# A change to a kernel

A Trainium2 kernel in raw Bass. Each change is traced through the code before it is run; then its result is given, and at the end why.

## The inputs

From the reference program:

~~~python
D_MODEL = 2048
BATCH = 1
SEQ = 256
DEPTH = 2
D_MIX = D_MODEL
D_POOL = D_MIX // 2
POOL_WINDOWS = (2, 4, 8, 16)
N_POOL_GROUPS = len(POOL_WINDOWS)
POOL_C = D_POOL // N_POOL_GROUPS
N_HEADS = 8
NOPE_DIM = 128
ROPE_DIM = 64
V_DIM = 128
D_ATT = N_HEADS * V_DIM
Q_LORA = D_MODEL // 4
KV_LORA = D_MODEL // 4
ROPE_THETA = 10000.0
Q_BLOCK = 128
D_IN = D_POOL + Q_LORA + KV_LORA + ROPE_DIM
D_FF = 5632
CONV_W = 3
PLE_DIM = 256
EPS = 1e-6
kernel_name = 'hybrid_pool_mla_convffn_ple'
_drawn_inputs = setup_inputs
def setup_inputs(seed: int = 0) -> dict:
    key = jax.random.key(seed)
    ks = jax.random.split(key, 24)
    f32 = jnp.float32
    def nrm(k, shape, fan_in):
        return jax.random.normal(k, shape, f32) * (fan_in ** -0.5)
    def gain(k, shape):
        return 1.0 + 0.02 * jax.random.normal(k, shape, f32)
    return {
        'x': jax.random.normal(ks[0], (BATCH, SEQ, D_MODEL), f32),
        'p': jax.random.normal(ks[1], (DEPTH, BATCH, SEQ, PLE_DIM), f32),
        'positions': jnp.broadcast_to(jnp.arange(SEQ, dtype=jnp.int32), (BATCH, SEQ)),
        'norm_mix_g': gain(ks[2], (DEPTH, D_MODEL)),
        'w_in': nrm(ks[3], (DEPTH, D_MODEL, D_IN), D_MODEL),
        'pool_w': nrm(ks[4], (DEPTH, N_POOL_GROUPS, POOL_C, POOL_C), POOL_C),
        'pool_scale': gain(ks[5], (DEPTH, D_POOL)),
        'q_norm_g': gain(ks[6], (DEPTH, Q_LORA)),
        'w_uq': nrm(ks[7], (DEPTH, Q_LORA, N_HEADS * (NOPE_DIM + ROPE_DIM)), Q_LORA),
        'kv_norm_g': gain(ks[8], (DEPTH, KV_LORA)),
        'w_ukv': nrm(ks[9], (DEPTH, KV_LORA, N_HEADS * (NOPE_DIM + V_DIM)), KV_LORA),
        'w_out': nrm(ks[10], (DEPTH, D_MIX, D_MODEL), D_MIX),
        'norm_ffn_g': gain(ks[11], (DEPTH, D_MODEL)),
        'w_up': nrm(ks[12], (DEPTH, D_MODEL, 2 * D_FF), D_MODEL),
        'conv_w': nrm(ks[13], (DEPTH, CONV_W, D_FF), CONV_W),
        'conv_b': 0.01 * jax.random.normal(ks[14], (DEPTH, D_FF), f32),
        'w_down': nrm(ks[15], (DEPTH, D_FF, D_MODEL), D_FF),
        'norm_ple_g': gain(ks[16], (DEPTH, D_MODEL)),
        'w_ple': nrm(ks[17], (DEPTH, PLE_DIM, D_MODEL), PLE_DIM),
        'w_ple_gate': nrm(ks[18], (DEPTH, D_MODEL, D_MODEL), D_MODEL),
        'final_norm_g': gain(ks[19], (D_MODEL,)),
    }
def setup_inputs(seed=0):
    import zlib
    import numpy as np
    out = dict(_drawn_inputs(seed))
    spreads = {}
    factors = {'norm_mix_g': 3.844,
     'pool_scale': 3.944,
     'q_norm_g': 8.0,
     'kv_norm_g': 8.0,
     'norm_ffn_g': 3.499,
     'conv_b': 8.0,
     'norm_ple_g': 8.0,
     'final_norm_g': 2.917}
    for name, (base, spread) in spreads.items():
        noise = np.random.default_rng([zlib.crc32(name.encode()), seed]).standard_normal(out[name].shape)
        drawn = base * np.exp(spread * noise) if base else spread * noise
        out[name] = __import__('jax').numpy.asarray(drawn.astype(out[name].dtype))
    for name, factor in factors.items():
        out[name] = (out[name] * factor).astype(out[name].dtype)
    return out
~~~

## The kernel

This version passes the check below. Parts that the changes do not touch are left out, as marked.

~~~python
from contextlib import ExitStack
import numpy as np
import concourse.bass as bass
from concourse import mybir
P = 128
F32 = mybir.dt.float32
F32R = mybir.dt.float32r
I32 = mybir.dt.int32
ACT = mybir.ActivationFunctionType
ALU = mybir.AluOpType
POOL_WINDOWS = (2, 4, 8, 16)
HEADS, NOPE, ROPE, VDIM = 8, 128, 64, 128
# ... lines 13 to 22 left out
BLK = 512
# ... lines 24 to 33 left out
def layer_plan(d_model, d_ff):
# ... lines 35 to 39 left out
    for name, n in (("cq", per_block), ("ckr", 6), ("pool", 2 * per_block), ("uq", 3),
                    ("ukv", 4), ("poolw", 1), ("out", n_blk * per_block), ("ffn", units * 3 * per_block),
# ... lines 42 to 45 left out
    for name, n in (("cq", 1), ("ckv", 1), ("kr", 1), ("pool", 2), ("qrope", 1), ("qnope", 2), ("knope", 2),
                    ("v", 2), ("poolw", 2), ("out", n_blk), ("ffn", 2 + ACC_UNIT * (units - 1) + n_blk),
# ... lines 48 to 51 left out
    for name, n in (("mix", kt // 2), ("cq", 2), ("kr", 1), ("ckv", 2), ("diff", 4), ("qrope", 2),
                    ("heads", 3 * HEADS), ("ffn_norm", kt // 2), ("rows", ROWS_JOBS), ("ffn", 4 + JOB_UNIT * (units - 1)),
# ... lines 54 to 71 left out
    for name, ends in (("out", (11, 15, 23, 31)), ("ffn", (7, 7)),
                       ("ple", (1, 1, 9, 17, 19, 19, 27, 35))):
        for i, m in enumerate(ends):
# ... lines 75 to 91 left out
def build(nc, x, p, positions, norm_mix_g, w_in, pool_w, pool_scale, q_norm_g, w_uq, kv_norm_g, w_ukv,
# ... lines 93 to 111 left out
    M_UNIT = 2 * CH["ffn"] + 4 * (KT // 4)
    M_DOWN = M_UNIT + (UNITS - 1) * UNIT_HALVES
    SCALE = float(NOPE + ROPE) ** -0.5
# ... lines 115 to 120 left out
    assert BLOCKS % 2 == 0 and JOBS % T_BANKS == 0 and JB["ffn"] % T_BANKS == 0 and BL["ffn"] % 2 == 0
    JS, JT, JY = head_jobs(JB["heads"])
    LAST = plan["last"]
    FFN_JOBS = JB["p"] - JB["ffn"]
    POOL_JOBS = 4
    TURNS = JOBS - POOL_JOBS - (ROWS_JOBS - 1) - FFN_JOBS - (P_JOBS - 1)
    def turned(l, job):
        n = job
        for name, skipped in (("diff", POOL_JOBS), ("rows", ROWS_JOBS - 1), ("ffn", FFN_JOBS), ("p", P_JOBS - 1)):
# ... lines 130 to 133 left out
    POOL_S = 3 * KT
    FKT = D_FF // P
    TAP = [POOL_S + PKT + t * FKT for t in range(3)]
# ... lines 137 to 141 left out
    with ExitStack() as ctx:
        def sb(name, shape, dt=F32, scope=ctx):
            return scope.enter_context(nc.sbuf_tensor(name, shape, dt))
        def sem(name):
            return ctx.enter_context(nc.semaphore(name))
# ... lines 147 to 149 left out
        rstd = {n: rstds[:, i, :] for i, n in enumerate(("mix", "q", "kv", "ffn", "ple", "final"))}
# ... lines 151 to 248 left out
        t_done = sem("t_done")
        x_landed = [sem(f"x_landed{i}") for i in range(N_BLK)]
        mix_landed = sem("mix_landed")
        rows_landed = sem("rows_landed")
        conv_landed = sem("conv_landed")
        lat_landed = sem("lat_landed")
        pos_landed = sem("pos_landed")
        p_landed = sem("p_landed")
        fin_landed = sem("fin_landed")
        stored = sem("stored")
        pool_setup = sem("pool_setup")
        dve_setup = sem("dve_setup")
        act_setup = sem("act_setup")
        prm_t = sem("prm_t")
        prm_ready = sem("prm_ready")
        h_ready = sem("h_ready")
        sq_done = sem("sq_done")
        sq_lat_done = sem("sq_lat_done")
        rstd_step = sem("rstd_step")
        rstd_done = sem("rstd_done")
        lat_norm = sem("lat_norm")
        hT_hi = sem("hT_hi")
        lat_hi = sem("lat_hi")
        kr_out = sem("kr_out")
        kr_step = sem("kr_step")
        kr_hi = sem("kr_hi")
        u_lo = sem("u_lo")
        win_step = sem("win_step")
        diff_done = sem("diff_done")
        diff_hi = sem("diff_hi")
        diff_lo = sem("diff_lo")
        qr_step = sem("qr_step")
        qr_hi = sem("qr_hi")
        qk_hi = sem("qk_hi")
        v_hi = sem("v_hi")
        ypool_hi = sem("ypool_hi")
        s_ready = sem("s_ready")
        e_done = sem("e_done")
        p_rec = sem("p_rec")
        p_norm = sem("p_norm")
        s_sum = sem("s_sum")
        pt_hi = sem("pt_hi")
        y_hi = sem("y_hi")
        rows_wide = sem("rows_wide")
        rows_done = sem("rows_done")
        gate_step = sem("gate_step")
        up_done = sem("up_done")
        gate_lo = sem("gate_lo")
        up_lo = sem("up_lo")
        conv_step = sem("conv_step")
# ... lines 299 to 305 stand in the diff
        g_hi = sem("g_hi")
        g_lo = sem("g_lo")
        p_hi = sem("p_hi")
        ple_step = sem("ple_step")
        fin_done = sem("fin_done")
        fin_gained = sem("fin_gained")
        fin_wide = sem("fin_wide")
        fin_step = sem("fin_step")
        fin_last = sem("fin_last")
        first_rows = sem("first_rows")
        h_part = sem("h_part")
        corners_zero = sem("corners_zero")
        corner_folded = sem("corner_folded")
        h_kept = sem("h_kept")
        s_step = sem("s_step")
        s_split_hi = sem("s_split_hi")
        s_split_lo = sem("s_split_lo")
        t_made = sem("t_made")
        staged = sem("staged")
        added = sem("added")
        stage_free = sem("stage_free")
        stage_seen = sem("stage_seen")
        sums = ((corner_b[:, 0], corner_b[:, 1], corner_b[:, 2], corner_b[:, 3]),
                (corner_3[:, 0], corner_3[:, 1], corner_3[:, 2], corner_4[:, :]))
        LAT_Q, LAT_KV = 0, LKT
        DIFF = 2 * LKT
        Q_T, K_T = 0, HEADS
        HJ = KT // 2
        SQ = N_BLK - 1
        STEPS = 4 + 2 + 2 + 4 + 5
        WIN_STEPS = 1 + 2 * (2 + 1) + sum(w.bit_length() for w in POOL_WINDOWS)
        def half_of(m):
            return m % HALF_SLOTS
        def span(m):
            i = m // 2 - CH["ckr"]
            n = LATE[i % len(LATE)] // 2 * LW if 0 <= i < 2 * len(LATE) else HALF
            return (m % 2) * n, n
        def block_ready(eng, l, b):
            eng.wait_ge(w_used, l * HALVES + (HALF_SLOTS + LAST[b] + 1))
        def halves_used(eng, l, m, w=None):
            base = l * HALVES if w is None else l * HALVES + w * UNIT_HALVES
            eng.wait_ge(w_used, base + (HALF_SLOTS + m + 1))
        def chunk_of(m):
            return m // 2 if m < M_DOWN else (m - EXTRA) // 2
        B11, B21, B22, T1, T3, T4, T2 = range(CORNERS)
        FORM_AT = 8
        BANKS_FIRST = ((3, 0), (1,), (2,))
        T_ORDER = (T1, T3, T2, T4)
        TAKEN = (B11, T1, T3, T2, T4)[0:TAKES]
        KEPT = (B21, B22, T4)[0:KEEPS]
# ... lines 356 to 513 left out
        def _(pool):
# ... lines 515 to 522 left out
            for i, value in enumerate((1.0 / D, 1.0 / LORA, EPS, -0.5, 0.5)):
# ... lines 524 to 544 left out
                pool.dma_start(prm_all[:, 0:L, c0:c0 + LKT], g.rearrange("l (p k) -> p l k", k=LKT)).then_inc(
                    lat_landed, 16)
            def factor(done, src, dst, n_terms, step0, halved=False):
                k = 0
                pool.wait_ge(rstd_done, done + 1)
                if src.shape[-1] == N_BLK and len(src.shape) == 3:
                    pool.tensor_tensor(part[:, :, :], src[:, :, 0:2], src[:, :, 2:4], ALU.add).then_inc(rstd_step, 1)
                    pool.wait_ge(rstd_step, step0 + 1)
                    pool.tensor_tensor(mean[:, :], part[:, :, 0], part[:, :, 1], ALU.add).then_inc(rstd_step, 1)
                    pool.wait_ge(rstd_step, step0 + 2)
                    k, src = 2, mean[:, :]
                pool.tensor_tensor(mean[:, :], src, consts[:, n_terms, :], ALU.mult).then_inc(rstd_step, 1)
                pool.wait_ge(rstd_step, step0 + k + 1)
                pool.tensor_tensor(mean[:, :], mean[:, :], consts[:, C_EPS, :], ALU.add).then_inc(rstd_step, 1)
                pool.wait_ge(rstd_step, step0 + k + 2)
                ins = pool.tensor_tensor(dst[:, :], mean[:, :], consts[:, C_POWER, :], ALU.pow)
                if halved:
                    ins.then_inc(rstd_step, 1)
                    pool.wait_ge(rstd_step, step0 + k + 3)
                    ins = pool.tensor_tensor(dst[:, :], dst[:, :], consts[:, C_HALF, :], ALU.mult)
                ins.then_inc(rstd_done, 1)
            p_v = p.rearrange("l o (t p) n -> l p (o t) n", p=P)
            pool.sem_inc(rstd_done, 1)
            pool.sem_inc(stage_free, 2)
            for l in range(L):
                pool.wait_ge(sq_done, TT * (3 * N_BLK * l + SQ + 2))
                factor(5 * l + 0, sumsq[:, :, :], rstd["mix"], C_D, STEPS * l)
                pool.wait_ge(sq_lat_done, 2 * TT * l + TT)
                factor(5 * l + 1, sumsq_lat[:, 0, :], rstd["q"], C_LORA, STEPS * l + 4)
                pool.wait_ge(sq_lat_done, 2 * TT * l + 2 * TT)
                factor(5 * l + 2, sumsq_lat[:, 1, :], rstd["kv"], C_LORA, STEPS * l + 6)
                pool.wait_ge(sq_done, TT * (3 * N_BLK * l + SQ + N_BLK + 2))
                factor(5 * l + 3, sumsq[:, :, :], rstd["ffn"], C_D, STEPS * l + 8)
                block_ready(pool, l, BL["ffn"])
                pool.dma_start(p_tok[:, :, :], p_v[bass.ds(l, 1)].rearrange("l p t n -> p (l t) n")).then_inc(
                    p_landed, 16)
                pool.memset(corner_b[:, :, :], 0.0).then_inc(corners_zero, 1)
                pool.memset(corner_3[:, :, :], 0.0).then_inc(corners_zero, 1)
                pool.memset(corner_4[:, :], 0.0).then_inc(corners_zero, 1)
                pool.wait_ge(corners_zero, 3 * l + 3)
                def products_added(v, second):
                    p1, p7, p6, p5 = sums[second]
                    for i, dst in enumerate((p1, p5, p7, p6)):
                        pool.wait_ge(staged, taken(l, v, second, i + 1))
                        pool.sem_inc(stage_seen, 1)
                        pool.dma_start(dst, stage[:, second, i, :], accum_op=ALU.add).then_inc(added, 16)
                    pool.wait_ge(added, 16 * TAKES * phases(l, v, second))
                    pool.sem_inc(stage_free, 1)
                with pool.Fori(1, UNITS - 1) as u:
                    products_added(u - 1, 0)
# ... lines 595 to 604 stand in the diff
            pool.wait_ge(h_ready, 3 * N_BLK * L)
            pool.dma_start(fin_g[:, :], final_norm_g.rearrange("(o n) -> o n", o=1).broadcast_to([P, D])).then_inc(
                fin_landed, 16)
            pool.wait_ge(fin_landed, 16)
            for j in range(N_BLK - 1):
                pool.wait_ge(h_ready, 3 * N_BLK * L + 1 + j)
                cols = slice(j * BLK, (j + 1) * BLK)
                pool.tensor_tensor(h_g[:, :, cols], h[:, :, cols],
                                   fin_g[:, cols].unsqueeze(1).broadcast_to([P, TT, BLK]), ALU.mult).then_inc(
                                       fin_gained, 1)
            pool.wait_ge(rstd_done, 5 * L + 1)
            pool.wait_ge(sq_done, TT * (3 * N_BLK * L + SQ + 1))
            k = STEPS * L
            for dst, a, b, op in ((part[:, :, 0], sumsq[:, :, 0], sumsq[:, :, 1], ALU.add),
                                  (part[:, :, 1], part[:, :, 0], sumsq[:, :, 2], ALU.add),
                                  (part[:, :, 0], part[:, :, 1], consts[:, C_D, :], ALU.mult),
                                  (part[:, :, 1], part[:, :, 0], consts[:, C_EPS, :], ALU.add)):
                pool.tensor_tensor(dst, a, b, op).then_inc(rstd_step, 1)
                k += 1
                pool.wait_ge(rstd_step, k)
            for t in range(TT):
                pool.wait_ge(fin_step, t + 1)
                pool.tensor_tensor(rstd["final"][:, t:t + 1], mean[:, t:t + 1], consts[:, C_POWER, t:t + 1],
                                   ALU.pow).then_inc(rstd_done, 1)
        @block.scalar
        def _(act):
            copy = nc.scalar.activation
            act.sem_inc(staged, TAKES)
            act.dma_start(rows_g[0:KT], norm_mix_g.rearrange("l (k p) -> k l p", p=P)).then_inc(mix_landed, 16)
            act.dma_start(h[:, :, 0:S], x_v[:, :, 0:S]).then_inc(x_landed[0], 16)
            act.dma_start(h[:, :, S:BLK], x_v[:, :, S:BLK]).then_inc(x_rest, 16)
            def split(l, m):
                c = chunk_of(m)
                if m % HALVES == 0:
                    act.wait_ge(first_landed, l * 16 + (m // HALVES * 16 + 16))
                elif l == 0 and m == 2:
                    act.wait_ge(second_landed, 16)
                else:
                    act.wait_ge(raw_landed[c % RAW_SLOTS],
                                l * (CHUNKS // RAW_SLOTS * 16) + (c // RAW_SLOTS * 16 + 16))
                act.wait_ge(w_used, l * HALVES + m + 1)
                at, n = span(m)
                copy(w_hi[:, half_of(m), 0:n], raw[:, c % RAW_SLOTS, at:at + n], ACT.Copy).then_inc(hi_done, 1)
            def steps(l, a, b):
                for m in range(a, b):
                    if l * HALVES + m + AHEAD < L * HALVES:
                        split(l, m + AHEAD)
            act.sem_inc(sq_done, TT)
            def gained(l, job, dst, kt, gain, done):
                act.wait_ge(t_ready, turned(l, job))
                for i in range(2):
                    ins = copy(dst[0][:, kt + i, :], tps[:, job % T_BANKS, i * S:(i + 1) * S], ACT.Copy,
                               scale=scalar_of(gain + i))
# ... lines 658 to 662 left out
            copy(w_hi[:, 0, 0:BLK], raw[:, 0, 0:BLK], ACT.Copy).then_inc(quarter_hi, 1)
# ... lines 664 to 666 left out
            copy(w_hi[:, 0, BLK:HALF], raw[:, 0, BLK:HALF], ACT.Copy).then_inc(hi_done, 1)
# ... lines 668 to 688 left out
            def last_tanh(l, t):
# ... lines 690 to 695 left out
                copy(sg[:, 1, t, :], acc[b % 2][:, t, :], ACT.Tanh, scale=rstd["ple"][:, t:t + 1]).then_inc(
                    acc_free[b % 2], 1)
            def whole(l, b, bank, dst, done):
                copy(dst, acc[b % 2][:, bank, :], ACT.Copy).then_inc(done, 1)
            for l in range(L):
# ... lines 701 to 725 left out
                def latent(i):
                    b = BL["cq"] + 2 * i
                    block_ready(act, l, b)
                    if i == 0:
                        act.wait_ge(rstd_done, 5 * l + 2)
                        for t in range(TT):
                            copy(lat[:, i, t, :], acc[b % 2][:, t, :], ACT.Copy,
                                 scale=rstd["mix"][:, t:t + 1]).then_inc(acc_free[b % 2], 1)
                    else:
                        for t in range(TT):
                            copy(kr_in[:, t, :], acc[b % 2][:, t, KVR:LW], ACT.Copy,
                                 scale=rstd["mix"][:, t:t + 1]).then_inc(kr_out, 1)
                        for t in range(TT):
                            copy(lat[:, i, t, LW:LORA], acc[b % 2][:, t, 0:KVR], ACT.Copy,
                                 scale=rstd["mix"][:, t:t + 1]).then_inc(acc_free[b % 2], 1)
# ... lines 741 to 755 left out
                for t in range(TT):
                    copy(lat[:, 1, t, 0:LW], acc[b % 2][:, t, 0:LW], ACT.Copy,
                         scale=rstd["mix"][:, t:t + 1]).then_inc(acc_free[b % 2], 1)
# ... lines 759 to 765 left out
                copy(k_hi[:, :], bank, ACT.Copy).then_inc(kr_hi, 1)
# ... lines 767 to 769 left out
                def pooled(i):
                    u = u_pool[i][:, :, PAD:PAD + S]
                    if i == 0:
                        for k in range(2):
                            b = BL["pool"] + k
                            block_ready(act, l, b)
                            copy(u[:, 2 * k:2 * k + 2, :], acc[b % 2][:, :, S:2 * S], ACT.Copy).then_inc(u_lo, 1)
                    else:
                        halves_used(act, l, 2 * CH["pool"] + 15)
                        copy(u[:, 0:3, :], tps[:, 1:4, S:2 * S], ACT.Copy).then_inc(u_lo, 1)
                        copy(u[:, 3, :], tps[:, 0, S:2 * S], ACT.Copy).then_inc(u_lo, 1)
                def diffs(i, k):
                    act.wait_ge(diff_done, 4 * l + 2 * i + k + 1)
                    kt = DIFF + 4 * i + 2 * k
                    copy(xb[0][:, kt:kt + 2, :], u_pool[i][:, 2 * k:2 * k + 2, PAD:PAD + S], ACT.Copy).then_inc(
# ... lines 785 to 792 left out
                def qk(b, kt, number=None):
# ... lines 794 to 797 left out
                    for k in range(2):
                        copy(xa[0][:, kt + 2 * k:kt + 2 * k + 2, :], acc[b % 2][:, k, :].rearrange(
                            "p (a b) -> p a b", b=S), ACT.Copy).then_inc(qk_hi, 1)
# ... lines 801 to 807 left out
                for i in range(2):
# ... lines 809 to 811 left out
                    copy(q_both[0:ROPE, 2 * i:2 * i + 2, 0, :], pair[0:ROPE], ACT.Copy)
                    copy(q_both[ROPE:P, 2 * i:2 * i + 2, 1, :], pair[ROPE:P], ACT.Copy).then_inc(qr_hi, 1)
# ... lines 814 to 827 left out
                def pool_rows(n):
                    b = BL["poolw"] + n
                    block_ready(act, l, b)
                    for k in range(4):
                        kt = 4 * n + k
                        copy(xb[0][:, kt, :], acc[b % 2][:, k // 2, (k % 2) * S:(k % 2 + 1) * S], ACT.Copy,
                             scale=scalar_of(POOL_S + kt)).then_inc(ypool_hi, 1)
                for i in range(HEADS + 2):
# ... lines 836 to 839 left out
                    if i >= 2:
                        act.wait_ge(t_ready, turned(l, JY[i - 2]))
                        copy(xb[0][:, PKT + i - 2, :], tps[:, JY[i - 2] % T_BANKS, 0:S], ACT.Copy).then_inc(y_hi, 1)
                    if 1 <= i <= HEADS:
                        act.wait_ge(t_ready, turned(l, JT[i - 1]))
                        copy(pt[0][:, :], tps[:, JT[i - 1] % T_BANKS, 0:3 * P], ACT.Copy).then_inc(pt_hi, 1)
                    if i < HEADS:
                        act.wait_ge(s_ready, HEADS * l + i + 1)
                        copy(prob[:, i % 2, 0:P], prob[:, i % 2, 0:P], ACT.Exp, bias=nmx[:, i % 2, 0:1],
                             scale=SCALE, accum_out=psums[:, i % 2, 0:1])
                        copy(prob[:, i % 2, P:3 * P], prob[:, i % 2, P:3 * P], ACT.Exp, bias=nmx[:, i % 2, 1:2],
                             scale=SCALE, accum_out=psums[:, i % 2, 1:2]).then_inc(e_done, 1)
                    if i == 1:
                        pool_rows(1)
                        steps(l, 50, 51)
                    elif 1 < i <= HEADS:
                        steps(l, 49 + i, 50 + i)
                def norm_job(job0, i, dst, gain):
                    gained(l, job0 + i, dst, 2 * i, gain + 2 * i, hT_hi)
                def out_job(j):
                    for i in (2 * j, 2 * j + 1):
                        norm_job(JB["ffn_norm"], i, xa, G_FFN)
                steps(l, 59, 66)
                squares(l, 0, 1)
                out_job(0)
                steps(l, 66, 70)
                squares(l, 1, 2)
                out_job(1)
                steps(l, 70, 78)
                squares(l, 2, 3)
                out_job(2)
                steps(l, 78, 86)
                squares(l, 3, 4)
                out_job(3)
                def split_u(v, n):
                    at, half = raw_half(n)
                    c = CH["ffn"] + 2 * (KT // 4) + at
                    m = M_UNIT + n
                    act.wait_ge(raw_landed[c % RAW_SLOTS], l * (CHUNKS // RAW_SLOTS * 16)
                                + v * (UNIT_CHUNKS // RAW_SLOTS * 16) + (c // RAW_SLOTS * 16 + 16))
                    if form_of(n) in T_ORDER:
                        act.wait_ge(t_made, made(l, v, n // PHASE, T_ORDER.index(form_of(n)) + 1))
                    act.wait_ge(w_used, l * HALVES + v * UNIT_HALVES + (m + 1))
                    copy(w_hi[:, half_of(m), :], raw[:, c % RAW_SLOTS, half * HALF:(half + 1) * HALF],
                         ACT.Copy).then_inc(hi_done, 1)
                def gate_low(used):
                    for k in range(2):
                        used()
                        copy(gate_f[:, 2 * k:2 * k + 2, :], acc[k][:, :, S:2 * S], ACT.Copy).then_inc(gate_lo, 1)
                def silu(u):
                    act.wait_ge(conv_done, UNITS * l + u + 1)
                    copy(gate_f[:, :, :], conv[:, :, :], ACT.Silu).then_inc(silu_done, 1)
                def up_low(u, used):
# ... lines 893 to 898 stand in the diff
                        copy(conv[:, ft, :], gate_f[:, ft, :], ACT.Identity,
                             bias=prm[:, bass.ds(4 * u + (BIAS + ft), 1)],
                             scale=prm[:, bass.ds(4 * u + (TAP[2] + ft), 1)]).then_inc(tap_done, 1)
                def first_unit():
                    m0 = 2 * CH["ffn"]
                    steps(l, m0 + 2, m0 + 9)
                    gate_low(lambda: block_ready(act, l, BL["ffn"]))
                    steps(l, m0 + 9, m0 + 11)
                    tap_2(0)
                    steps(l, m0 + 11, m0 + 13)
                    silu(0)
                    steps(l, m0 + 13, m0 + 17)
                def unit(u, v, ends):
                    def go(a, b):
                        for n in range(a, b):
                            split_u(v, n + AHEAD)
                    def take(second, k, bank, scale=1.0):
                        halves_used(act, l, M_UNIT + PHASE * second + FORM_AT + k, v)
                        if k == B11:
                            act.wait_ge(stage_free, phases(l, v, second))
                        copy(stage[:, second, TAKEN.index(k), :], bank, ACT.Copy, scale=scale).then_inc(staged, 1)
                    up_low(u - 1, lambda: halves_used(act, l, M_UNIT - 1, v))
                    go(1, 3)
                    act.wait_ge(g_done, UNITS * l + u)
                    copy(gt[0][:, :, :], conv[:, :, :], ACT.Copy).then_inc(g_hi, 1)
                    go(3, 5)
                    act.wait_ge(s_step, 4 * (UNITS - 1) * l + 4 * v + 4)
                    copy(s_hi[:, :, :, :].rearrange("p c k s -> p (c k s)"), up_f[:, :, :].rearrange("p a s -> p (a s)"),
                         ACT.Copy).then_inc(s_split_hi, 1)
                    go(5, 10)
                    take(0, B11, tps[:, 0, :])
                    go(10, 13)
                    take(0, T1, tps[:, 3, :])
                    go(13, 14)
                    take(0, T3, tps[:, 0, :])
                    go(14, 16)
                    take(0, T2, tps[:, 2, :])
                    gate_low(lambda: halves_used(act, l, M_UNIT + 7, v))
                    go(16, 18)
                    tap_2(u)
                    if not ends:
                        go(18, 23)
                        silu(u)
                        go(23, 25)
                        take(1, B11, acc[0][:, 0, :])
                        go(25, 28)
                        take(1, T1, acc[1][:, 1, :])
                        go(28, 29)
                        take(1, T3, acc[0][:, 0, :])
# ... lines 948 to 969 stand in the diff
                    take(1, T2, tps[:, 2, :])
                first_unit()
                with act.Fori(1, UNITS - 1) as u:
                    unit(u, u - 1, False)
                unit(UNITS - 1, UNITS - 2, True)
                d0 = M_DOWN
                def ple_job(j):
                    for i in (2 * j, 2 * j + 1):
                        norm_job(JB["ple_norm"], i, xb, G_PLE)
                steps(l, d0, d0 + 1)
                act.wait_ge(t_ready, turned(l, JB["p"]))
                copy(ppt[0][:, :, :].rearrange("p a b -> p (a b)"), tps[:, JB["p"] % T_BANKS, :], ACT.Copy).then_inc(
                    p_hi, 1)
                steps(l, d0 + 1, d0 + 3)
                e0 = d0 + 2 * N_BLK
                def pw_out(i):
                    for k in range(2):
                        b = BL["ple"] + 4 * i + k
                        if k == 0:
                            act.wait_ge(pair_ready, 5 * l + 4 + i)
                        else:
                            block_ready(act, l, b)
                        for t in range(TT):
                            copy(pw[:, i, t, k * BLK:(k + 1) * BLK], acc[b % 2][:, t, :], ACT.Copy).then_inc(
                                acc_free[b % 2], 1)
                def gate_tanh(j):
                    b = BL["ple"] + 2 + j + 2 * (j // 2)
                    if j < N_BLK - 1:
                        block_ready(act, l, b)
                    if j == 0:
                        act.wait_ge(rstd_done, 5 * l + 6)
                    if j >= 2:
                        act.wait_ge(h_ready, 3 * N_BLK * l + N_BLK + 2 * N_BLK + j - 1)
                    for t in range(TT):
                        if j == N_BLK - 1:
                            last_tanh(l, t)
                        else:
                            copy(sg[:, j % 2, t, :], acc[b % 2][:, t, :], ACT.Tanh,
                                 scale=rstd["ple"][:, t:t + 1]).then_inc(acc_free[b % 2], 1)
                for j in range(N_BLK - 1):
                    squares(l, j, N_BLK + j + 1)
                    if j % 2 == 0:
                        act.wait_ge(stage_free, phases(l, UNITS - 2, j // 2) + 2)
                    ple_job(j)
                    steps(l, d0 + 3 + 2 * j, d0 + 5 + 2 * j)
                squares(l, 3, 2 * N_BLK)
                steps(l, d0 + 9, e0 + 2)
                pw_out(0)
                ple_job(3)
                steps(l, e0 + 2, e0 + 12)
# ... lines 1020 to 1042 left out
            def scale_rows(t):
                act.wait_ge(rstd_done, 5 * L + 2 + t)
                act.wait_ge(fin_gained, 2)
                copy(h_g[:, t, 0:2 * BLK], h_g[:, t, 0:2 * BLK], ACT.Copy, scale=rstd["final"][:, t:t + 1]).then_inc(
# ... lines 1047 to 1059 left out
        def _(dve):
# ... lines 1061 to 1111 left out
            def angles():
# ... lines 1113 to 1119 left out
                for i in range(2):
                    step(dve.tensor_scalar(turns[:, i], ang[:, :, :], float(1.0 / (2.0 * np.pi)), 0.25 * i, ALU.mult,
                                           ALU.add))
                after()
                magic = 1.5 * 2.0 ** 23
                step(dve.tensor_scalar(turns[:, :], turns[:, :], magic, None, ALU.add))
# ... lines 1126 to 1131 left out
                for i in range(2):
                    step(dve.scalar_tensor_tensor(red[:, i], turns[:, i], -parts[0], ang[:, :, :], ALU.mult, ALU.add))
                after()
                for c in parts[1:]:
                    step(dve.scalar_tensor_tensor(red[:, :], turns[:, :], -c, red[:, :], ALU.mult, ALU.add))
                    after()
                step(dve.tensor_scalar(red[:, 1], red[:, 1], float(np.pi / 2), None, ALU.add))
# ... lines 1139 to 1149 left out
            for l in range(L):
# ... lines 1151 to 1166 left out
                def latent(i):
                    dve.wait_ge(rstd_done, 5 * l + 3 + i)
                    for t in range(TT):
                        ins = dve.tensor_scalar(lat[:, i, t, :], lat[:, i, t, :],
                                                rstd[("q", "kv")[i]][:, t:t + 1], None, ALU.mult)
# ... lines 1172 to 1192 left out
                dve.tensor_tensor(o2, o2, kr_tmp[:, 1], ALU.add).then_inc(kr_step, 1)
                dve.wait_ge(kr_step, 3 * l + 2)
                dve.wait_ge(rstd_done, 5 * l + 2)
                for t in range(TT):
                    dve.tensor_scalar(u_pool[1][:, t, PAD:PAD + P], ident[:, :], 0.0, rstd["mix"][:, t:t + 1], ALU.mult,
                                      ALU.add)
# ... lines 1199 to 1216 left out
                def pooled(i):
# ... lines 1218 to 1221 left out
                    for k in range(2):
# ... lines 1223 to 1229 left out
                        win_next(dve.tensor_tensor(u[:, tiles, :], bank, u[:, tiles, :], ALU.add))
# ... lines 1231 to 1239 left out
                def windows(i, k):
# ... lines 1241 to 1245 left out
                    while shift < w:
                        to = win[:, flip]
                        win_ready()
                        win_next(dve.tensor_tensor(to[:, :, PAD:PAD + S], src[:, :, PAD:PAD + S],
                                                   src[:, :, PAD - shift:PAD + S - shift], ALU.add))
# ... lines 1251 to 1278 left out
                for t in range(TT):
# ... lines 1280 to 1292 left out
                    dve.tensor_tensor(o2, o2, tmp[1], ALU.add).then_inc(qr_step, 1)
# ... lines 1294 to 1343 left out
                for i in range(HEADS + 2):
                    k = i % 2
                    if i < HEADS:
# ... lines 1347 to 1349 left out
                        dve.tensor_tensor(prob[:, k, 0:P], bank[:, P:2 * P], mask[:, P:2 * P], ALU.add).then_inc(
                            s_sum, 1)
                        dve.tensor_tensor_reduce(prob[:, k, P:3 * P], bank[:, 2 * P:4 * P], mask[:, :], 1.0, MASKED,
                                                 ALU.add, ALU.max, mx[:, k, 1:2])
                        dve.wait_ge(s_sum, HEADS * l + i + 1)
                        dve.tensor_tensor_reduce(prob[:, k, 0:P], bank[:, 0:P], prob[:, k, 0:P], 1.0, MASKED,
                                                 ALU.add, ALU.max, mx[:, k, 0:1]).then_inc(t_done, 1)
# ... lines 1357 to 1384 left out
                def add_block(l, b, j, kept=None):
                    block_ready(dve, l, b)
                    for t in range(TT):
                        hb = h[:, t, j * BLK:(j + 1) * BLK]
                        if b < BL["ffn"]:
                            ins = dve.tensor_tensor(hb, acc[b % 2][:, t, :], hb, ALU.add)
# ... lines 1391 to 1397 left out
                    dve.wait_ge(corner_folded, 8 * l + 4 * (j // 2) + 2 * (j % 2) + 2)
# ... lines 1399 to 1402 left out
                def by_token(dst, src, t):
                    return dve.scalar_tensor_tensor(dst, src, rstd["ffn"][:, t:t + 1], dst, ALU.mult, ALU.add)
# ... lines 1405 to 1423 left out
                def split_u(v, n):
                    at, half = raw_half(n)
                    slot = (CH["ffn"] + 2 * (KT // 4) + at) % RAW_SLOTS
# ... lines 1427 to 1431 left out
                def t_sum(v, second, k):
                    c = CH["ffn"] + 2 * (KT // 4) + PHASE_CHUNKS * second
# ... lines 1434 to 1443 left out
                def s_sums(v, k):
# ... lines 1445 to 1447 left out
                    dst, a, b, op = ((s_f[:, 1], a21, a22, ALU.add), (s_f[:, 2], a11, a21, ALU.subtract),
# ... lines 1449 to 1457 left out
                def gate_sum(u, k):
                    dve.wait_ge(gate_lo, 2 * UNITS * l + 2 * u + (k + 1))
                    dve.tensor_tensor(gate_f[:, 2 * k:2 * k + 2, :], acc[k][:, :, 0:S], gate_f[:, 2 * k:2 * k + 2, :],
                                      ALU.add).then_inc(gate_step, 1)
# ... lines 1462 to 1466 left out
                def tap_1(u):
                    for ft in range(4):
                        dve.wait_ge(tap_done, 4 * UNITS * l + 4 * u + (ft + 1))
                        dve.scalar_tensor_tensor(conv[:, ft, 1:S], gate_f[:, ft, 0:S - 1], tap(u, 1, ft), conv[:, ft, 1:S],
                                                 ALU.mult, ALU.add).then_inc(conv_step, 1)
                def tap_0(u):
                    for ft in range(4):
                        dve.wait_ge(conv_step, 4 * UNITS * l + 4 * u + (ft + 1))
                        ins = dve.scalar_tensor_tensor(conv[:, ft, 2:S], gate_f[:, ft, 0:S - 2], tap(u, 0, ft),
                                                       conv[:, ft, 2:S], ALU.mult, ALU.add)
                    ins.then_inc(conv_done, 1)
                def up_sum(u):
                    dve.wait_ge(up_lo, UNITS * l + u + 1)
                    dve.tensor_tensor(up_f[:, :, :], tps[:, :, 0:S], up_f[:, :, :], ALU.add).then_inc(up_done, 1)
# ... lines 1481 to 1485 left out
                def first_unit():
                    m0 = 2 * CH["ffn"]
                    def rows_spread():
                        dve.wait_ge(rstd_done, 5 * l + 5)
                        for t in range(TT):
                            ins = dve.tensor_scalar(up_f[:, t, 0:P], ident[:, :], 0.0, rstd["ffn"][:, t:t + 1],
                                                    ALU.mult, ALU.add)
                        ins.then_inc(rows_wide, 1)
                    def rows_kept():
                        dve.wait_ge(t_ready, turned(l, JB["rows"]))
                        dve.tensor_copy(rstd_row[:, :], tps[:, JB["rows"] % T_BANKS, 0:S]).then_inc(t_done, ROWS_JOBS)
                        dve.wait_ge(t_done, JOBS * l + (JB["ffn"] + T_BANKS))
# ... lines 1498 to 1514 left out
                def corners_summed(second, k):
                    p1, p7, p6, p5 = sums[second]
                    dst, src = ((p6, p1), (p7, p6), (p6, p5), (p5, p7))[k]
                    if k == 0:
                        dve.wait_ge(stage_free, phases(l, UNITS - 2, second) + 2)
                    else:
                        dve.wait_ge(corner_folded, 8 * l + 4 * second + k)
                    dve.tensor_tensor(dst, dst, src, ALU.add).then_inc(corner_folded, 1)
                def unit(u, v, ends):
                    def go(a, b):
                        for n in range(a, b):
                            split_u(v, n + AHEAD)
# ... lines 1527 to 1565 left out
                    go(18, 19)
                    tap_0(u)
                    go(19, 20)
                    t_sum(v, 1, 1)
                    if ends:
                        corners_summed(0, 0)
                        corners_summed(0, 1)
                    t_sum(v, 1, 2)
                    go(20, 22)
                    t_sum(v, 1, 3)
                    t_sum(v, 1, 4)
                    if ends:
                        corners_summed(0, 2)
                        corners_summed(0, 3)
                    if not ends:
                        go(22, 26)
                        from_bank(1, B21, acc[0][:, 1, :])
                        go(26, 27)
                        from_bank(1, B22, acc[1][:, 0, :])
                        go(27, 29)
                        from_bank(1, T4, acc[0][:, 1, :])
                        go(29, 30)
                        return
                    go(22, 23)
                    up_sum(u)
                    go(23, 24)
                    gated(u)
                    go(24, 26)
                    dve.wait_ge(g_hi, UNITS * l + UNITS)
                    lo(xa[1][:, 0:4, :], conv[:, :, :], xa[0][:, 0:4, :]).then_inc(g_lo, 1)
                    go(26, 27)
                    from_bank(1, B21, acc[1][:, 0, :])
                    from_bank(1, B22, acc[1][:, 1, :])
                    go(27, 28)
                    from_bank(1, T4, tps[:, 1, :])
                    go(28, 30)
                first_unit()
                with dve.Fori(1, UNITS - 1) as u:
                    unit(u, u - 1, False)
                unit(UNITS - 1, UNITS - 2, True)
                d0 = M_DOWN
                e0 = d0 + 2 * N_BLK
                bd = BL["ple"] - N_BLK
                def ple_job(j):
                    for i in (2 * j, 2 * j + 1):
                        gained(l, JB["ple_norm"] + i, xb, 2 * i, G_PLE + 2 * i, hT_hi, 3 * HJ * l + 2 * HJ + i + 1)
                steps(l, d0, d0 + 1)
                dve.wait_ge(p_hi, l + 1)
                two = lambda x: x[:, :, :].rearrange("p a b -> p (a b)")
                lo(two(ppt[1]), tps[:, JB["p"] % T_BANKS, :], two(ppt[0])).then_inc(t_done, P_JOBS)
# ... lines 1616 to 1623 stand in the diff
                        corners_summed(1, 0)
                        corners_summed(1, 1)
                        add_block(l, bd + 2, 2, (p1, p7))
                        corners_summed(1, 2)
                        corners_summed(1, 3)
                        add_block(l, bd + 3, 3, (p6, p5))
                    steps(l, d0 + 2 + 2 * j, d0 + 3 + 2 * j)
                    ple_job(j)
                    steps(l, d0 + 3 + 2 * j, d0 + 4 + 2 * j)
                def last_gain(t, cols):
                    dve.wait_ge(fin_landed, 16)
                    dve.tensor_tensor(h_g[:, t, cols], h[:, t, cols], fin_g[:, cols], ALU.mult).then_inc(fin_last, 1)
                def mean_of(t):
                    dve.wait_ge(sq_done, TT * (3 * N_BLK * L + SQ + 1) + t + 1)
                    dve.wait_ge(rstd_step, STEPS * L + 4)
                    dve.scalar_tensor_tensor(mean[:, t:t + 1], sumsq[:, t, SQ:SQ + 1], 1.0 / D, part[:, t:t + 1, 1],
                                             ALU.mult, ALU.add).then_inc(fin_step, 1)
                def scaled(t, cols):
                    dve.wait_ge(rstd_done, 5 * L + 2 + t)
                    dve.wait_ge(fin_gained, N_BLK - 1)
                    dve.wait_ge(fin_last, t + 1)
                    dve.tensor_scalar(h_g[:, t, cols], h_g[:, t, cols], rstd["final"][:, t:t + 1], None,
                                      ALU.mult).then_inc(fin_done, 1)
                def gate(j):
                    b = BL["ple"] + 2 + j + 2 * (j // 2)
                    if j < N_BLK - 1:
                        dve.wait_ge(acc_free[b % 2], BLOCKS * l + 2 * (b // 2 + 2))
                    if j % 2 == 0:
                        bp = BL["ple"] + 4 * (j // 2) + 1
                        dve.wait_ge(acc_free[bp % 2], BLOCKS * l + 2 * (bp // 2 + 2))
                    pj = slice((j % 2) * BLK, (j % 2 + 1) * BLK)
                    def opened(t):
                        sgt = sg[:, j % 2, t, :]
                        dve.scalar_tensor_tensor(sgt, sgt, 1.0, pw[:, j // 2, t, pj], ALU.add,
                                                 ALU.mult).then_inc(ple_step, 1)
                    def added(t):
                        hb = h[:, t, j * BLK:(j + 1) * BLK]
                        dve.wait_ge(ple_step, TT * N_BLK * l + TT * j + t + 1)
                        return dve.scalar_tensor_tensor(hb, sg[:, j % 2, t, :], 0.5, hb, ALU.mult, ALU.add)
                    if j < N_BLK - 1:
                        for t in range(TT):
                            opened(t)
                        for t in range(TT):
                            ins = added(t)
                    elif l < L - 1:
                        for t in range(TT):
                            dve.wait_ge(acc_free[b % 2], BLOCKS * l + (2 * (b // 2 + 1) + t + 1))
                            opened(t)
                            ins = added(t)
                            if t < TT - 1:
# ... lines 1674 to 1707 left out
        def _(pe):
# ... lines 1709 to 1808 left out
            for l in range(L):
# ... lines 1810 to 2111 left out
                def first_unit():
                    m0 = 2 * CH["ffn"]
                    bank_of = gate_bank(BL["ffn"], None)
# ... lines 2115 to 2126 left out
                    by_rows(m0 + 8, up_bank(JB["ffn"], None), 0, 8)
# ... lines 2128 to 2157 left out
                def unit(u, v, ends):
                    b0, j0 = BL["ffn"] + 2, JB["ffn"] + 4
# ... lines 2160 to 2314 left out
~~~

## The check

Each version is built for the chip and then run in the instruction-level simulator with its race detector on. The run must end, and the outputs must be finite and agree with the reference within bounds. A version can fail by a data race, a semaphore race, a deadlock, NaN or inf, wrong values, a read of memory that it has not written, or a refusal by the build. The simulator fills memory that was never written with NaN and refuses most reads of bytes that still belong to an earlier tile. The race detector takes semaphore waits and drains, with what follows from them, as order. Queue order serves between TensorE's matmuls and transposes, except in the row-tile case below; on another engine it does not order a compute instruction's write after an earlier compute instruction's read, whatever the distance. It also counts as data races, when nothing orders them, two engines on one PSUM bank and 32-partition quadrant, reads included; two matmuls from different row tiles of one tiling mode into one bank and quadrant; and two Pool instructions in which different Q7 cores both read or both write the same 16 partitions, the cores being counted from each operand's start partition. A wait on an engine's compute instruction covers its earlier compute instructions. Most reads of SBUF or PSUM bytes last written under another tensor's name are refused, padding included.

## Change 1, to the kernel above

~~~diff
--- before.py
+++ after.py
@@ -299,7 +299,7 @@
         tap_done = sem("tap_done")
         h_taken = sem("h_taken")
         first_scaled = sem("first_scaled")
-        first_added = sem("first_added")
+        first_added = [sem(f"first_added{i}") for i in range(2)]
         silu_done = sem("silu_done")
         conv_done = sem("conv_done")
         g_done = sem("g_done")
@@ -595,10 +595,11 @@
                     products_added(u - 1, 1)
                 products_added(UNITS - 2, 0)
                 p1, p7, p6, p5 = sums[0]
-                for k, (held, t, j) in enumerate(((p1, 0, 0), (p6, 0, 1), (p7, 1, 0), (p5, 1, 1))):
+                for k, (held, t, j) in enumerate(((p1, 0, 0), (p7, 1, 0), (p6, 0, 1), (p5, 1, 1))):
                     pool.wait_ge(first_scaled, 4 * l + k + 1)
                     pool.sem_inc(stage_seen, 1)
-                    pool.dma_start(h[:, t, j * BLK:(j + 1) * BLK], held, accum_op=ALU.add).then_inc(first_added, 16)
+                    pool.dma_start(h[:, t, j * BLK:(j + 1) * BLK], held, accum_op=ALU.add).then_inc(
+                        first_added[j], 16)
                 products_added(UNITS - 2, 1)
                 pool.wait_ge(sq_done, TT * (3 * N_BLK * l + SQ + 2 * N_BLK + 2))
                 factor(5 * l + 4, sumsq[:, :, :], rstd["ple"], C_D, STEPS * l + 12, halved=True)
@@ -893,6 +894,11 @@
                     used()
                     act.wait_ge(conv_done, UNITS * l + u + 1)
                     copy(up_f[:, :, :], tps[:, :, S:2 * S], ACT.Copy).then_inc(up_lo, 1)
+                def first_scaled_by_token(j):
+                    p1, p7, p6, p5 = sums[0]
+                    act.wait_ge(corner_folded, 8 * l + 4)
+                    for t, held in enumerate(((p1, p7), (p6, p5))[j]):
+                        copy(held, held, ACT.Copy, scale=rstd["ffn"][:, t:t + 1]).then_inc(first_scaled, 1)
                 def tap_2(u):
                     act.wait_ge(gate_step, 3 * UNITS * l + 3 * u + 3)
                     for ft in range(4):
@@ -948,22 +954,19 @@
                         go(29, 31)
                         take(1, T2, acc[1][:, 0, :])
                         return
-                    go(18, 20)
-                    p1, p7, p6, p5 = sums[0]
-                    for k, (held, t) in enumerate(((p1, 0), (p6, 0), (p7, 1), (p5, 1))):
-                        go(20 + k, 21 + k)
-                        if k == 0:
-                            silu(u)
-                        act.wait_ge(corner_folded, 8 * l + (1, 3, 4, 4)[k])
-                        copy(held, held, ACT.Copy, scale=rstd["ffn"][:, t:t + 1]).then_inc(first_scaled, 1)
+                    go(18, 23)
+                    silu(u)
+                    go(23, 24)
                     up_low(u, lambda: halves_used(act, l, M_UNIT + PHASE + 7, v))
                     go(24, 25)
                     take(1, B11, acc[0][:, 0, :])
+                    first_scaled_by_token(0)
                     go(25, 26)
                     act.wait_ge(g_done, UNITS * l + UNITS)
                     copy(xa[0][:, 0:4, :], conv[:, :, :], ACT.Copy).then_inc(g_hi, 1)
                     go(26, 28)
                     take(1, T1, acc[0][:, 1, :])
+                    first_scaled_by_token(1)
                     go(28, 29)
                     take(1, T3, tps[:, 0, :])
                     go(29, 30)
@@ -1616,8 +1619,7 @@
                 steps(l, d0 + 1, d0 + 2)
                 for j in range(N_BLK):
                     if j < 2:
-                        if j == 0:
-                            dve.wait_ge(first_added, 64 * l + 64)
+                        dve.wait_ge(first_added[j], 32 * l + 32)
                         add_block(l, bd + j, j)
                     elif j == 2:
                         p1, p7, p6, p5 = sums[1]
~~~

### Trace

1. The hunks in order.
 - (a) `first_added` becomes a list of two semaphores.
 - (b) Pool's loop order becomes p1, p7, p6, p5, and each DMA increments `first_added[j]`.
 - (c) ACT gains `first_scaled_by_token(j)`, which waits `corner_folded >= 8l+4` and scales two of the `sums[0]` tiles in place.
 - (d) In ACT's `ends` unit the four interleaved scalings go. `silu(u)` moves from after `go(20,21)` to after `go(18,23)`. The two new calls stand after `take(1, B11)` and after `take(1, T1)`.
 - (e) DVE waits `first_added[j] >= 32l+32` for j = 0 and j = 1, in place of one wait for 64l+64.

2. Names and coverage. `sums[0]` unpacks as p1, p7, p6, p5 = `corner_b[:, 0..3]`. Old pairs were (p1, t0, j0), (p6, t0, j1), (p7, t1, j0) and (p5, t1, j1). The helper's `enumerate(((p1, p7), (p6, p5))[j])` gives p1 t0 and p7 t1 for j=0, then p6 t0 and p5 t1 for j=1. The scale column `rstd["ffn"][:, t:t+1]` and the Pool tuple `(p1,0,0),(p7,1,0),(p6,0,1),(p5,1,1)` agree with these. Splits are still complete: 18..22, 23, 24, 25, 26..27, 28, then the rest. None is lost or doubled.

3. `first_scaled` order. Does the k-th increment belong to the tile Pool sends k-th? ACT issues p1, p7, p6, p5; Pool waits 4l+1, 4l+2, 4l+3, 4l+4 and sends p1, p7, p6, p5. In layer 0 the values are 1 to 4, in layer 1 they are 5 to 8. The increments ride on the activations, so each DMA source is finished when its wait opens. Had only one of the two orders been changed, p6 would be sent unscaled; both changed.

4. Folding. `corners_summed(0, k)` does p6+=p1, p7+=p6, p6+=p5, p5+=p7, with `corner_folded` going to 8l+1 .. 8l+4. Is any tile scaled while a fold still needs it unscaled? p7 is read at k=3, and every scaling now waits 8l+4, which is at or after each old threshold (1, 3, 4, 4). The accumulating DMAs into these tiles precede: Pool waits `added`, then increments `stage_free`; DVE's k=0 waits `stage_free >= phases+2`; `corner_folded` carries that to ACT. Race-free, and the values are the final ones.

5. `first_added[j]` counts. Two DMAs share each semaphore in a layer, and the Trainium skill's DMA page warns that a partial count of two in-flight DMAs tells nothing about which landed. Layer 0 gives 2×16 = 32 on each and DVE waits 32; layer 1 gives 64 and DVE waits 64. That is the complete sum, so nothing partial is trusted. Could layer 1's increments meet layer 0's wait? Layer 1's DMAs follow ACT's scaling, which follows DVE's later `corner_folded`, which follows DVE's layer 0 waits. No.

6. DVE no longer holds j=0 back for j=1's DMAs. `add_block(l, bd, 0)` works on `h[:, t, 0:512]`, while DMAs for p6 and p5 write `h[:, t, 512:1024]` for t = 0, 1. The bytes are disjoint. For j=1 DVE waits `first_added[1]` before touching 512:1024. The same columns are what the accumulate reads and writes back, so the skill's warning about an accumulating DMA beside another access of the same bytes is met by that wait. Later readers of block 1 come after DVE's add; the increment in `add_block` is in left-out lines.

7. Next layer's `memset(corner_b)`: are the four DMA reads done? Both lists' full counts are waited by DVE in the j loop, before blocks 0 and 1 of `h` are finished. Pool waits a `sq_done` that needs those blocks before the `ple` factor, and the next layer's memset is later still. Covered as with the single wait.

8. Deadlock, silu. DVE's `tap_0(u)` after `go(18, 19)` gives `conv_done`. Between there and `go(22, 23)` DVE prints only `t_sum`, folds and splits. Its `up_sum(u)` waits `up_lo`, which ACT gives after `go(23, 24)`, as before. ACT's splits 21 and 22 now precede silu, and no printed DVE line needs `silu_done` before `up_sum`. `silu` writes `gate_f` after `conv_done`, which closes tap reads.

9. Deadlock, scaling. `first_scaled_by_token(0)` needs DVE past `corners_summed(0, 3)`, which stands before DVE's `go(22, 23)`. ACT has by then split through n=24, more than DVE needs there. The old code waited for 8l+4 after n=22, so the demand is weaker now.

10. Deadlock, Pool. Pool sits at `first_scaled` until ACT has passed `take(1, T1)`, and only then begins `products_added(UNITS - 2, 1)`. Does ACT's `take(1, B11)` need that? It waits `stage_free >= phases(l, v, 1)`. `added` waits 16·TAKES·phases for the phase itself, so phases counts completed ones; with the initial `sem_inc(stage_free, 2)` the wait asks for two phases earlier, (UNITS-3, 1), finished inside Pool's loop. T1, T3 and T2 carry no such wait.

11. `stage_seen` is still incremented four times per layer here, but its waiters, if there are any, are in left-out lines. A cycle would need TensorE, before its T1 half, to wait for B11 being seen. The takes printed for this unit use `acc[0][:,0]`, `acc[0][:,1]`, `tps` 0 and 2, and DVE uses `acc[1]` 0, 1 and `tps` 1: all different, so no printed bank reuse asks for it. After T1 the scaling proceeds at once.

12. Legality and space. The activation keeps its operands: SBUF in place with a [P,1] scale. The accumulating DMA stays on Pool, where the skill places accumulate. One more semaphore brings no visible pressure.

13. Weighing. No fault was found. The riskiest new access is DVE's add on block 0 while DMAs into block 1 are in flight; disjoint columns and `dve.wait_ge(first_added[j], 32 * l + 32)` close it. What remains is any unseen use of `stage_seen`. The forecast is a pass.

Verdict before the run: it passes the check (chance of passing: 88 in 100).

### Result

The version passed the check.

## Why change 1 passed

A near version failed with a semaphore race:

~~~text
SemaphoreRace: DVE (I-4944) waits for semaphore $174 first_added >= 32, which can be met by Pool (I-1003) (incremented it to 16), Pool (I-1006) (incremented it to 32) and also by Pool (I-1009) (incremented it to 48), Pool (I-1012) (incremented it to 64): on hardware the wait may pass after either.
~~~

From that version to this one:

~~~diff
--- before.py
+++ after.py
@@ -300,5 +300,5 @@
         h_taken = sem("h_taken")
         first_scaled = sem("first_scaled")
-        first_added = sem("first_added")
+        first_added = [sem(f"first_added{i}") for i in range(2)]
         silu_done = sem("silu_done")
         conv_done = sem("conv_done")
@@ -599,5 +599,6 @@
                     pool.wait_ge(first_scaled, 4 * l + k + 1)
                     pool.sem_inc(stage_seen, 1)
-                    pool.dma_start(h[:, t, j * BLK:(j + 1) * BLK], held, accum_op=ALU.add).then_inc(first_added, 16)
+                    pool.dma_start(h[:, t, j * BLK:(j + 1) * BLK], held, accum_op=ALU.add).then_inc(
+                        first_added[j], 16)
                 products_added(UNITS - 2, 1)
                 pool.wait_ge(sq_done, TT * (3 * N_BLK * l + SQ + 2 * N_BLK + 2))
@@ -1619,5 +1620,5 @@
                 for j in range(N_BLK):
                     if j < 2:
-                        dve.wait_ge(first_added, 64 * l + 32 * j + 32)
+                        dve.wait_ge(first_added[j], 32 * l + 32)
                         add_block(l, bd + j, j)
                     elif j == 2:
~~~

The place most likely to break is the early add of block 0. DVE used to wait for all four accumulating DMAs (`64 * l + 64`); now it adds block 0 after only two. The near version tried that with one shared semaphore: `dve.wait_ge(first_added, 64 * l + 32 * j + 32)`. In layer 0, j = 0 this is `first_added >= 32`, and the message says it can be met by Pool I-1003 and I-1006 (to 16, 32) and also by I-1009 and I-1012 (to 48, 64). All four DMAs can be in flight together, so 32 does not say which two landed. On that reading DVE could add into `h[:, t, 0:512]` while p1 or p7 is still being accumulated.

Here `first_added[j]` receives only block j's two DMAs: 2 × 16 = 32 per layer, and DVE waits `32 * l + 32`, the whole count so far. No other DMA can fill it.

The rule comes from the message and from the Trainium skill's DMA page: two DMAs in flight on one semaphore make a partial count meaningless, and an accumulate must finish before other access to its bytes.

Tile pairing also holds: ACT scales p1, p7, p6, p5 and Pool sends them in that order, after `corner_folded` reaches 8l+4.

On a chip. No chip run of this version is shown, and a pass in the simulator leaves that open.

The trace in hindsight. The forecast was right. Step 5 decided it: two DMAs per semaphore per layer, waits of 32 then 64, full counts, with the shared-semaphore hazard named. Step 6 supplies the disjoint columns, 0:512 and 512:1024.

Step 11's bank list is right: four for ACT and three for DVE, all different. Step 3 is false in one half of its aside: had only Pool's order been changed, p7 and not p6 would be sent before its scaling; p6 is the tile at risk only if ACT's order alone had changed.

Step 10's reading of `phases` and step 11's of `stage_seen` rested on left-out lines; step 6 left DVE's increment to unseen lines. The pass settles the deadlock doubts in the simulator.

To carry over. When one wait on several in-flight DMAs is split into earlier waits, check that each increment of its semaphore that a wait does not count is ordered after that wait or after the increments it counts, and that the DMAs counted there are exactly those writing the bytes used next.
